# A change to a kernel

A Trainium2 kernel in raw Bass. Each change is traced through the code before it is run; then its result is given, and at the end why.

## The inputs

From the reference program:

~~~python
D_MODEL = 1024
BATCH = 1
SEQ = 256
DEPTH = 1
SSM_GROUP = 16
SSM_STATE = 64
SSM_WIDTH = D_MODEL // 2
SSM_GROUPS = SSM_WIDTH // SSM_GROUP
HEAD_DIM = 64
N_HEADS = D_MODEL // HEAD_DIM
N_KV = N_HEADS // 4
HPG = N_HEADS // N_KV
ATTN_WIDTH = N_HEADS * HEAD_DIM
KV_WIDTH = N_KV * HEAD_DIM
CMP_BLOCK = 32
CMP_STRIDE = 16
CMP_HIDDEN = 4 * HEAD_DIM
SLC_BLOCK = 64
SLC_TOPK = 16
WINDOW = 512
Q_CHUNK = 64
FORCED_SCORE = 1e4
IN_WIDTH = ATTN_WIDTH + 6 * KV_WIDTH + 3 * N_HEADS + SSM_WIDTH + 2 * D_MODEL
N_GROUPS = 4
EXP_PER_GROUP = 8
N_EXPERTS = N_GROUPS * EXP_PER_GROUP
TOPK_IN_GROUP = 2
D_EXPERT = D_MODEL // 4
MOE_BLOCK = 128
EPS = 1e-6
NEG = -1e30
GRID_W = 64
CTX_LEN = 256
NA_HEADS = 8
NA_WIN_R = 8
NA_WIN_C = 16
GQA_HEADS = 8
GQA_KV_HEADS = 2
Q_BLOCK = 128
ROPE_THETA = 10000.0
N_EXPERTS_2 = 32
TOP_K = 4
D_FF = D_MODEL
SWIGLU_LIMIT = 7.0
SWIGLU_ALPHA = 1.702
EXPERT_BLOCK = 128
NORM_EPS = 1e-6
NA_WIDTH = NA_HEADS * HEAD_DIM
IN_COLS = sum(IN_SPLITS)
def setup_inputs(seed=0):
    out = dict(first_inputs(seed))
    for name, value in second_inputs(seed + 1).items():
        if name != "x":
            out[name + "_2"] = value
    return out
def setup_inputs(seed=0):
    import zlib
    import numpy as np
    out = dict(_drawn_inputs(seed))
    spreads = {}
    factors = {'ada_b': 2.86,
     'norm1_g': 8.0,
     'ssm_lam_re': 8.0,
     'ssm_lam_im': 3.211,
     'ssm_log_dt': 3.302,
     'ssm_b_re': 4.525,
     'ssm_b_im': 6.224,
     'ssm_c_re': 5.281,
     'ssm_c_im': 4.282,
     'nsa_cmp_pos': 8.0,
     'norm2_g': 2.701,
     'moe_b_group': 8.0,
     'moe_b_expert': 7.041,
     'g_pre_mix_2': 2.766,
     'g_post_ffn_2': 4.008,
     'rpb_2': 4.691,
     'g_qnorm_2': 4.212,
     'g_knorm_2': 6.384,
     'b_router_2': 3.074,
     'b_gu_2': 8.0,
     'b_dn_2': 8.0}
    for name, (base, spread) in spreads.items():
        noise = np.random.default_rng([zlib.crc32(name.encode()), seed]).standard_normal(out[name].shape)
        drawn = base * np.exp(spread * noise) if base else spread * noise
        out[name] = __import__('jax').numpy.asarray(drawn.astype(out[name].dtype))
    for name, factor in factors.items():
        out[name] = (out[name] * factor).astype(out[name].dtype)
    return out
~~~

## The kernel

This version passes the check below. Parts that the changes do not touch are left out, as marked.

~~~python
from contextlib import ExitStack
import numpy as np
# ... lines 3 to 8 stand in the diff
AX = mybir.AxisListType
P = 128
T = 256
D = 1024
KD = D // P
TT = T // P
HD = 64
NCMP = 15
# ... lines 17 to 27 left out
CONST = {}
def constants():
    p = np.arange(P)
    parts = {}
    parts["ident"] = np.eye(P)
    parts["ones"] = np.ones((P, P))
    parts["causal"] = np.where(p[None, :] > p[:, None], NEG, 0.0)
    t = (np.arange(TT)[None, :] * P + p[:, None])
    end = np.arange(NCMP) * 16 + 31
    parts["cmpmask"] = np.where(end[None, None, :] <= t[:, :, None], 0.0, NEG).reshape(P, -1)
# ... lines 38 to 42 left out
    parts["time"] = np.broadcast_to(np.arange(T)[None, :], (P, T))
# ... lines 44 to 55 left out
    at, cols = 0, []
# ... lines 57 to 66 left out
    def mark(self, sem, key):
        name = self.names[id(sem)]
        assert (name, key) not in self.values, (name, key)
        self.n[name] = self.values[name, key] = self.n.get(name, 0) + 1
        return 1
    def nth(self, sem, key):
        return 1 if self.known is None else self.known[self.names[id(sem)], key]
def program(nc, A, const, out, known):
    counts = Counts(known)
    mark, nth = counts.mark, counts.nth
    with ExitStack() as ctx:
# ... lines 78 to 86 left out
        def cst(name, a=None, b=None):
            at, n = CONST[name]
            return K[:, at + (a or 0):at + (n if b is None else b)]
        ring = sb("ring", [P, RING, SLOT])
        xT = sb("xT", [P, KD, T])
        hT = sb("hT", [P, KD, 2 * T])
# ... lines 93 to 107 left out
        ps = ctx.enter_context(nc.psum_tensor("ps", [P, 8, 512], F32))
# ... lines 109 to 117 left out
        class Lay:
            def __init__(self, at=0):
                self.at = at
            def __call__(self, *shape):
                v = carve(self.at, *shape)
                self.at += int(np.prod(shape))
                return v
        L = Lay()
        qT = L(KD, T)
        kslc = L(4, T)
        kwin = L(4, T)
        vslc = L(TT, 256)
        vwin = L(TT, 256)
        gates = L(TT, 48)
        uT = L(4, T)
        kcT = L(60)
        vcN = L(4, HD)
        s_at = L.at
        kcmp = hN[:, 0, :].rearrange("p (g t) -> p g t", t=T)
        vcmp = hN[:, 1, :].rearrange("p (g t) -> p g t", t=T)
        bbT = L(2, 4, P)
        cT = L(2, 4, P)
        yT = L(4, T)
        fr = [L(T), L(T)]
        tabs = [L(2, T), L(2, T)]
        sa = L(2, T)
        sb_ = L(2, T)
        sw = L(2, T)
        sz = L(2, T)
        ss2 = [L(2, T), L(2, T)]
        hid = L(TT, P)
        small = L(24, 16)
        assert L.at <= ARENA, L.at
# ... lines 151 to 156 stand in the diff
        bR = carve(2048, 2, 256)
        bbuf = carve(2560, 2, 256)
        LA = Lay(s_at)
        Eb = [LA(1024), LA(1024)]
        PT = [LA(1024), LA(1024)]
        sgl = LA(2, 2, T)
        mgd = hN[:, :, :].rearrange("p a b -> p (a b)").rearrange("p (k t) -> p k t", t=T)
        yS = LA(4, T)
        oT = LA(KD, T)
# ... lines 166 to 176 left out
        at2 = L2.at
# ... lines 178 to 186 left out
        M = Lay()
# ... lines 188 to 196 left out
        glu = M(512)
# ... lines 198 to 218 left out
        def chunk(key, src, *shape):
            chunks.append((key, src, shape))
        def mod_chunk(g, k):
            w = A["ada_w" if g < 3 else "w_mod_2"][k * P:(k + 1) * P, (g % 3) * 2048:(g % 3 + 1) * 2048]
            chunk(("mod", g, k), w.rearrange("p (m c) -> p m c", c=512), 4, 512)
# ... lines 224 to 228 left out
        IN1 = [("u", 0, 2608), ("u", 1, 2864)] + [("q", c, c * 256) for c in range(4)] + \
              [("kcmp", 0, 1024), ("vcmp", 0, 1280), ("kslc", 0, 1536), ("kwin", 0, 2048),
               ("vslc", 0, 1792), ("vwin", 0, 2304)]
        for i, (n, c, at) in enumerate(IN1):
            chunk((n, c), wcols("w_in", at, at + 256), KD, 256)
            if i >= 1:
                mod_chunks(2 * i - 2, 2)
        chunk(("ng", 0), wcols("w_in", 2560, 2608), KD, 48)
        mod_chunks(22, 2)
        for kv in range(2):
            w = A["nsa_cmp_w1"][kv].rearrange("(c p) h -> p c h", p=P)
# ... lines 240 to 249 stand in the diff
        for c in range(4):
            chunk(("wo", c), wcols("w_out", c * 256, c * 256 + 256), KD, 256)
        n_front1 = len(chunks)
        moe1_at = n_front1
# ... lines 254 to 257 left out
        for n, c, at in IN2:
            chunk((n + "2", c), wcols("w_in_2", at, at + 256), KD, 256)
        for c in range(4):
            chunk(("ga2", c), wcols("w_in_2", 2304 + c * 256, 2560 + c * 256), KD, 256)
            chunk(("gb2", c), wcols("w_in_2", 3328 + c * 256, 3584 + c * 256), KD, 256)
            if c % 2 == 0:
                for x in "ab":
                    chunk(("oo" + x, c // 2), A["w_out_" + x + "_2"][:, c * 256:c * 256 + 512].rearrange("(k p) c -> p k c", p=P), 4, 512)
        for c in range(4):
            chunk(("w_o2", c), wcols("w_o_2", c * 256, c * 256 + 256), KD, 256)
        moe2_at = front2_at + len(chunks) - n1
        index = {}
        for i, (key, _, _) in enumerate(chunks):
# ... lines 271 to 276 left out
        def weights(eng, key):
            i = index[key]
            eng.wait_ge(full[i % RING], 16 * (i // RING + 1))
            return slot_ap(i, chunks[i if i < n1 else i - front2_at + n1][2])
# ... lines 281 to 289 left out
        xin = sem("x_in")
        filled = signal("psum_filled")
        emptied = signal("psum_emptied")
        vemptied = signal("psum_emptied_by_vector")
        madeV = signal("made_by_vector")
        madeA = signal("made_by_scalar")
# ... lines 296 to 299 left out
        S = {(n, kind): {x: sem(f"moe{n}_{kind}_{x}") for x in STEPS} for n in (1, 2) for kind in ("first", "more")}
# ... lines 301 to 315 left out
        def mm(*a, start, stop, **k):
            ins = nc.tensor.matmul(*a, start=start, stop=stop, **k)
            if pending[0] and start and not stop:
                ins.then_inc(freed, pending[0])
                pending[0] = 0
            return ins
# ... lines 322 to 347 left out
        for n, k in enumerate(("ssm_c_re", "ssm_c_im")):
            src = A[k].rearrange("g h p -> (g h) p").rearrange("(t q) p -> q t p", q=P)
            dst = cR[:, n, :].rearrange("p (t s c) -> p t s c", t=4, s=2)
# ... lines 351 to 363 left out
        def _(sp):
            sp.dma_start(K[:, :], const[:, :]).then_inc(xin, 16)
            sp.dma_start(hN[:, :, :], A["x"].rearrange("(a p) d -> p a d", p=P)).then_inc(xin, 16)
# ... lines 367 to 370 left out
            def load_moe1(group, wait):
# ... lines 372 to 382 left out
            for i in range(n1, len(chunks)):
                key, src, shape = chunks[i]
                at = index[key]
# ... lines 386 to 388 left out
                else:
                    sp.wait_ge(freed, n1 + at - RING - front2_at + 1)
                sp.dma_start(slot_ap(at, shape), src).then_inc(full[at % RING], 16)
# ... lines 392 to 416 left out
        def _(g):
            for dst, src in smalls:
                g.dma_start(dst, src).then_inc(tables_in, 16)
            g.wait_ge(madeA, nth(madeA, "cols"))
            for kv in range(2):
                g.wait_ge(emptied, nth(emptied, ("p1", 6 + kv)))
# ... lines 423 to 446 left out
        def _(pe):
            ident = cst("ident")
# ... lines 449 to 453 left out
            pe.wait_ge(xin, 32)
# ... lines 455 to 469 left out
            def modulation(g, k):
                w = weights(pe, ("mod", g, k))
                if k == 0 and g >= 1:
                    pe.wait_ge(emptied, nth(emptied, ("mod rows", g - 1)))
# ... lines 474 to 481 left out
            def turn_modulation(g):
                pe.wait_ge(emptied, nth(emptied, ("mod rows", g)))
                if g >= 1:
                    pe.wait_ge(vemptied if g == 1 else emptied, nth(vemptied if g == 1 else emptied, ("mod columns", g - 1)))
# ... lines 486 to 503 left out
            def take_bank():
                b = turn[0] % 2
                g = turn[0]
                if g >= 2:
                    pe.wait_ge(emptied, nth(emptied, ("p1", g - 2)))
# ... lines 509 to 527 left out
            def ssm_in(j):
                if j >= 2:
                    pe.wait_ge(vemptied, nth(vemptied, ("bu", j - 2)))
                elif j == 0:
                    pe.wait_ge(emptied, nth(emptied, "cT"))
# ... lines 533 to 552 left out
            def freeing(n=1):
                pending[0] += n
# ... lines 555 to 585 left out
            pe.wait_ge(emptied, nth(emptied, ("p1", turn[0] - 1)))
# ... lines 587 to 593 left out
            freeing(4)
# ... lines 595 to 606 left out
            for g in range(4):
                for m in range(2):
                    last = mm(ps[0:NCMP, 1, g * HD:(g + 1) * HD], hid[:, m, 64 + g * NCMP:64 + (g + 1) * NCMP], w2c[:, 1, m, :],
# ... lines 610 to 615 left out
            def seg(n, u):
                if n == 1:
                    g, tt, a = u
                    return (4, 16 if a == "cmp" else P * (tt + 1))
                return (2, 512)
            def scores(n, i, u):
                b = 2 * (i % 2)
                if i >= 2:
                    pe.wait_ge(madeA, nth(madeA, ("exp", n, i - 2)))
# ... lines 625 to 643 stand in the diff
                        q = (qaT if a == "na" else qbT)[64 * s:64 * s + 64, hp, tt * P:(tt + 1) * P]
                        kk = kaT[64 * s:64 * s + 64, hp, :] if a == "na" else kbT[64 * s:64 * s + 64, hp // 2, :]
                        o = ps[:, b + s, :]
                        last = mm(o, q, kk, start=True, stop=True)
                        if a == "na":
                            last = mm(o[:, 0:T], cst("mirror"), nab2[:, 2 * hp + s, :], start=False, stop=True, skip_group_check=True)
                last.then_inc(filled, mark(filled, ("S", n, i)))
            def turned(n, i, u):
# ... lines 652 to 655 left out
                ns, nk = seg(n, u)
                if nk == 16:
                    for s in range(ns):
                        last = nc.tensor.transpose(ps[0:NCMP, 4, s * P:(s + 1) * P], E_[:, s * 16:s * 16 + NCMP], ident)
                else:
                    for kb in range(nk // P):
                        for s in range(ns):
                            x = kb * ns + s
                            last = transpose(ps[:, 4 + x // 4, (x % 4) * P:(x % 4 + 1) * P], E_[:, s * nk + kb * P:s * nk + (kb + 1) * P])
                last.then_inc(filled, mark(filled, ("T", n, i)))
            def values(n, i, u):
                pe.wait_ge(madeA, nth(madeA, ("PT", n, i)))
                ns, nk = seg(n, u)
                pt = (PT if n == 1 else PT2)[i % 2].rearrange("p (k s q) -> p k s q", s=ns, q=P)
                if n == 1:
# ... lines 671 to 683 stand in the diff
                else:
                    a, hp, tt = u
                    if i >= 2:
                        pe.wait_ge(emptied, nth(emptied, ("O", n, i - 2)))
                    for par in range(2):
                        o = ps[64 * par:64 * par + 64, 6 + i % 2, 0:P]
                        for kb in range(4):
                            h = 2 * hp + par
# ... lines 692 to 697 stand in the diff
                turned(n, 0, units[0])
                for i, u in enumerate(units):
                    if i + 2 < len(units):
# ... lines 701 to 706 stand in the diff
            pe.wait_ge(madeA, nth(madeA, "kc"))
            pe.wait_ge(madeV, nth(madeV, "yD"))
            pe.wait_ge(emptied, nth(emptied, ("mod columns", 5)))
            attention(1, units1)
            w = weights(pe, ("glu", 0))
            for m in range(4):
                for k in range(4):
                    last = mm(ps[:, m // 2, (m % 2) * T:(m % 2 + 1) * T], w[:, k, m * P:(m + 1) * P], yS[:, k, :],
                              start=k == 0, stop=k == 3)
            last.then_inc(filled, mark(filled, "z"))
            freeing()
# ... lines 718 to 754 stand in the diff
                freeing()
            def moe_front(n, wr, nr, rbias):
                key = f"f{n}"
                sumsq(key, 0, hT[:, :, T:2 * T])
                pe.wait_ge(madeV, nth(madeV, "h" + key))
                for tt in range(TT):
                    for k in range(KD):
                        mm(ps[:, 5, tt * 64:tt * 64 + nr], hT[:, k, tt * P:(tt + 1) * P], wr[:, k, :], start=k == 0, stop=False)
                    last = mm(ps[:, 5, tt * 64:tt * 64 + nr], ones[0:1, :], rbias, start=False, stop=True)
                last.then_inc(filled, mark(filled, "logits" + key))
                for tt in range(TT):
                    for k in range(KD):
                        last = transpose(ps[:, 1 + tt * 2 + k // 4, (k % 4) * P:(k % 4 + 1) * P], hT[:, k, tt * P:(tt + 1) * P])
                last.then_inc(filled, mark(filled, "hN" + key))
                pe.wait_ge(madeV, nth(madeV, "chosen" + key))
                for tt in range(TT):
                    mm(ps[:, 5, 128 + tt * E:128 + (tt + 1) * E], cst("before"), Am[:, tt, :], start=True, stop=tt == 0)
# ... lines 772 to 959 left out
            def bank2():
                g = turn2[0]
                if g >= 4:
                    pe.wait_ge(emptied, nth(emptied, ("p2", g - 4)))
# ... lines 964 to 1008 left out
            pe.wait_ge(emptied, nth(emptied, "kbT"))
            pe.wait_ge(emptied, nth(emptied, ("p2", turn2[0] - 1)))
            pe.wait_ge(madeV, nth(madeV, ("bias", 0)))
            attention(2, units2)
            pe.wait_ge(emptied, nth(emptied, ("O", 2, len(units2) - 1)))
            for c in range(4):
# ... lines 1015 to 1025 left out
                for n in range(2):
                    for m in range(2):
                        mc = (c % 2) * 2 + m
# ... lines 1029 to 1056 left out
        def _(act_):
            a = nc.scalar.activation
            for dst, src in vectors:
                act_.dma_start(dst, src).then_inc(small_in, 16)
            def copy(dst, src, scale=1.0):
                return a(dst, src, ACT.Copy, scale=scale)
            def sqrt(key, dst):
                act_.wait_ge(madeV, nth(madeV, ("var", key)))
                a(dst, dst, ACT.Sqrt).then_inc(madeA, mark(madeA, ("std", key)))
            def square(key, src):
                a(hT[:, :, T:2 * T], src, ACT.Square).then_inc(madeA, mark(madeA, ("sq", key)))
# ... lines 1068 to 1077 left out
            act_.drain()
# ... lines 1079 to 1081 left out
            act_.drain()
            a(csil[:, :], cols[:, 0, 104:128], ACT.Sigmoid).then_inc(madeA, mark(madeA, "cols"))
# ... lines 1084 to 1089 left out
            def mod_rows(g):
                act_.wait_ge(filled, nth(filled, ("mod rows", g)))
                copy(mod_row.rearrange("p a b -> p (a b)"), ps[:, 3, :]).then_inc(emptied, mark(emptied, ("mod rows", g)))
            def mod_columns(g):
# ... lines 1094 to 1100 left out
                last.then_inc(emptied, mark(emptied, ("mod columns", g)))
# ... lines 1102 to 1115 left out
            def ssm_matrices():
# ... lines 1117 to 1119 left out
                last.then_inc(emptied, mark(emptied, "bbT"))
# ... lines 1121 to 1123 left out
                last.then_inc(emptied, mark(emptied, "cT"))
            turn = [0]
            nsin = [0]
            def take(fn):
                g = turn[0]
                act_.wait_ge(filled, nth(filled, ("p1", g)))
                fn(ps[:, g % 2, :]).then_inc(emptied, mark(emptied, ("p1", g)))
                turn[0] += 1
            def sines():
# ... lines 1133 to 1140 left out
                act_.drain()
# ... lines 1142 to 1144 left out
            for i, (n, c, _) in enumerate(IN1):
                if n in ("u", "q"):
                    dst = (uT if n == "u" else qT)[:, 2 * c:2 * c + 2, :]
                    take(lambda b: copy(dst, two(b), 0.125 if n == "q" else 1.0))
                elif n in ("kslc", "kwin"):
                    dst = kslc if n == "kslc" else kwin
# ... lines 1151 to 1181 left out
            copy(hid.rearrange("p a b -> p (a b)"), ps[:, 1, 0:256]).then_inc(madeA, mark(madeA, "hid"))
# ... lines 1183 to 1186 left out
            copy(vcN[0:NCMP, :, :].rearrange("p a b -> p (a b)"), ps[0:NCMP, 1, 0:256]).then_inc(madeA, mark(madeA, "kc"))
# ... lines 1188 to 1193 left out
            def seg(n, u):
                if n == 1:
                    g, tt, x = u
                    return (4, 16 if x == "cmp" else P * (tt + 1))
                return (2, 512)
            def exp(n, i, u):
# ... lines 1200 to 1202 left out
                ns, nk = seg(n, u)
                e_ = (Eb if n == 1 else E2)[i % 2]
                m = NCMP if nk == 16 else nk
                for s in range(ns):
                    bank, at = (2 * (i % 2) + s // 2, (s % 2) * nk) if n == 1 else (2 * (i % 2) + s, 0)
                    last = a(e_[:, s * nk:s * nk + m], ps[:, bank, at:at + m], ACT.Exp,
                             bias=stat[:, i % 2, s:s + 1], accum_out=stat[:, i % 2, 4 + s:5 + s])
                last.then_inc(madeA, mark(madeA, ("exp", n, i)))
            def turned(n, i, u):
                act_.wait_ge(filled, nth(filled, ("T", n, i)))
                ns, nk = seg(n, u)
                pt = (PT if n == 1 else PT2)[i % 2]
                if nk == 16:
                    last = copy(pt[0:NCMP, 0:4 * P], ps[0:NCMP, 4, :])
                else:
                    w = ns * nk
                    last = copy(pt[:, 0:w], ps[:, 4:6, :].rearrange("p a b -> p (a b)")[:, 0:w])
                last.then_inc(madeA, mark(madeA, ("PT", n, i)))
            def outs(n, i, u):
                if n == 1:
# ... lines 1223 to 1225 left out
                    act_.wait_ge(filled, nth(filled, ("O", n, i)))
                    last = copy(oT[:, 2 * g:2 * g + 2, tt * P:(tt + 1) * P], ps[:, 6, 0:2 * P].rearrange("p (a b) -> p a b", a=2))
                else:
                    x, hp, tt = u
# ... lines 1230 to 1235 stand in the diff
                turned(n, 0, units[0])
# ... lines 1237 to 1242 stand in the diff
            def sigmoids(key, c, prev):
                act_.wait_ge(filled, nth(filled, (key, c)))
                if c >= 1:
                    act_.wait_ge(madeV, nth(madeV, (prev, c - 1)))
                for n in range(2):
                    last = a(sgl[:, n, :, :].rearrange("p a b -> p (a b)"), ps[:, 2 + n, :], ACT.Sigmoid)
                last.then_inc(madeA, mark(madeA, ("sgl", key, c)))
            def moe_front(key, do_square=True):
# ... lines 1251 to 1255 left out
                for tt in range(TT):
                    for q in range(2):
                        if key == "f1":
                            last = copy(hN[:, tt, :].rearrange("t (k p) -> t k p", p=P)[:, :, q * 64:(q + 1) * 64],
                                        ps[:, 1 + tt * 2 + q, :].rearrange("t (p k) -> t k p", k=KD))
                        else:
                            last = copy(hN[:, tt, q * 512:(q + 1) * 512], ps[:, 1 + tt * 2 + q, :])
# ... lines 1263 to 1269 left out
            def moe(n):
                s, x = S[n, "first"], S[n, "more"]
                w = 512 if n == 2 else 256
                def block_of(s, q, onehotT):
                    act_.wait_ge(s["glu"], q)
                    a(sg[:, 0:w], glu[:, 0:w], ACT.Sigmoid, scale=1.702 if n == 2 else 1.0).then_inc(s["sig"], 1)
                    act_.wait_ge(s["turned"], q)
                    copy(actT.rearrange("p a b -> p (a b)")[:, 0:w], ps[:, 3, 0:w]).then_inc(s["actT"], 1)
                    act_.wait_ge(s["spreadT"], q)
                    copy(onehotT, ps[:, 3, T:2 * T] if n == 1 else ps[:, 1, 0:T]).then_inc(s["spread"], 1)
                run_experts(act_, n, lambda it, u, e, q, b: block_of(x, q + 1, ohtM),
                            lambda it, u, e: block_of(s, e + 1, ohtF[u % 2]))
# ... lines 1282 to 1291 stand in the diff
            square("fin", xT[:, :, :])
            sqrt("fin", rstd[:, 0:T])
            act_.wait_ge(madeV, nth(madeV, "x2"))
            square("n2", xT[:, :, :])
            sqrt("n2", rstd[:, 0:T])
            act_.wait_ge(filled, nth(filled, "ctx"))
            for tt in range(TT):
                for q in range(2):
                    last = copy(hT[:, 4 * q:4 * q + 4, T + tt * P:T + (tt + 1) * P], ps[:, 1 + tt * 2 + q, :].rearrange("p (k t) -> p k t", t=P))
            act_.drain()
            a(mgd, hT[:, :, T:2 * T], ACT.Square).then_inc(madeA, mark(madeA, ("sq", "ctx")))
            sqrt("ctx", rstd[:, T:2 * T])
            turn2 = [0]
            def take2(fn):
                g = turn2[0]
                act_.wait_ge(filled, nth(filled, ("p2", g)))
                fn(ps[:, g % 4, :]).then_inc(emptied, mark(emptied, ("p2", g)))
                turn2[0] += 1
            for h in range(2):
                def kv_b(b):
                    copy(kbN[:, 2 * h:2 * h + 2, :], two(b)[:, :, 0:P])
                    return copy(vbN[:, 2 * h:2 * h + 2, :], two(b)[:, :, P:2 * P])
                take2(kv_b)
            for c in range(2):
                take2(lambda b: copy(qbN[:, :, c * 256:(c + 1) * 256], two(b)))
            sqrt("heads", rn[:, 0:24])
            for m in range(4):
                take2(lambda b: copy(kaT[:, m, :], b))
            for c in range(2):
                for h in range(2):
                    take2(lambda b: copy(vN[:, 2 * h:2 * h + 2, c * 256:(c + 1) * 256], two(b)))
            for c in range(2):
                take2(lambda b: copy(qaT[:, 2 * c:2 * c + 2, :], two(b), 0.125))
            act_.wait_ge(filled, nth(filled, "qbT"))
            for n in range(2):
                last = copy(qbT[:, 2 * n:2 * n + 2, :], two(ps[:, 4 + n, :]), 0.125)
# ... lines 1328 to 1331 left out
            copy(kbT[0:64, 1, :], ps[0:64, 7, :]).then_inc(emptied, mark(emptied, "kbT"))
# ... lines 1333 to 1335 left out
            for c in range(4):
                act_.wait_ge(filled, nth(filled, ("y2", c)))
                copy(o2[:, 2 * c:2 * c + 2, :], two(ps[:, 4 + c, :]))
                last = a(hT[:, 2 * c:2 * c + 2, T:2 * T], two(ps[:, 4 + c, :]), ACT.Square)
# ... lines 1340 to 1344 left out
            for c in range(4):
                copy(o2[:, 2 * c:2 * c + 2, :], two(ps[:, 4 + c, :]))
                last = a(hT[:, 2 * c:2 * c + 2, T:2 * T], two(ps[:, 4 + c, :]), ACT.Square)
# ... lines 1348 to 1350 left out
            for tt in range(TT):
                for q in range(2):
                    last = copy(hN[:, tt, q * 512:(q + 1) * 512], ps[:, 1 + tt * 2 + q, :])
            last.then_inc(madeA, mark(madeA, "out"))
        @block.vector
        def _(v):
            V = nc.vector
            tt_, ts, stt = V.tensor_tensor, V.tensor_scalar, V.scalar_tensor_tensor
            def B(x, n):
                return x[:, :, None].broadcast_to([P, x.shape[1], n])
            def over(x, n):
                return x[:, None, :].broadcast_to([P, n, x.shape[1]])
            def rms(key, bank, dst, n=D):
                v.wait_ge(filled, nth(filled, ("ss", key)))
                ts(dst, ps[:, bank, 0:T], 1.0 / n, EPS, ALU.mult, ALU.add).then_inc(madeV, mark(madeV, ("var", key)))
                v.wait_ge(madeA, nth(madeA, ("std", key)))
                V.reciprocal(dst, dst)
                v.drain()
            def modulate(dst, src, r, gs, sh, key):
                for k in range(KD):
                    last = stt(dst[:, k, :], src[:, k, :], gs[:, k:k + 1], r, ALU.mult, ALU.mult)
                if sh is not None:
                    v.drain()
                    for k in range(KD):
# ... lines 1375 to 1380 stand in the diff
            v.wait_ge(madeA, nth(madeA, "cols"))
            tt_(csil[:, :], csil[:, :], cols[:, 0, 104:128], ALU.mult)
            v.drain()
            V.tensor_copy(cpad[:, :, 0:3], csil.rearrange("p (r k) -> p k r", k=KD)).then_inc(madeV, mark(madeV, "csil"))
            rms("n1", 5, rstd[:, 0:T])
            tt_(hT[:, :, 0:T], xT[:, :, :], over(rstd[:, 0:T], KD), ALU.mult)
# ... lines 1387 to 1389 left out
            def step(ins):
                v.drain()
# ... lines 1392 to 1419 left out
            v.drain()
            stt(gain[:, 0, :], mod1[:, 8:16], 1.0, cols[:, 0, 48:56], ALU.add, ALU.mult).then_inc(madeV, mark(madeV, "gain1"))
            v.drain()
# ... lines 1423 to 1443 left out
            def fraction(j):
# ... lines 1445 to 1449 left out
                stt(f, cst("time"), th, f, ALU.mult, ALU.subtract).then_inc(madeV, mark(madeV, ("fr", j)))
            fraction(0)
            fraction(1)
            for j in range(16):
# ... lines 1454 to 1463 left out
                v.drain()
# ... lines 1465 to 1488 left out
            def maxima(n, i, u):
                v.wait_ge(filled, nth(filled, ("S", n, i)))
                ns, nk = seg(n, u)
                sc = ps[:, 2 * (i % 2):2 * (i % 2) + 2, 0:ns * nk // 2].rearrange("p a (s k) -> p a s k", k=nk)
                m = NCMP if nk == 16 else nk
                dst = stat[:, i % 2, 0:ns].rearrange("p (a s) -> p a s", a=2)
                V.tensor_reduce(dst, sc[:, :, :, 0:m], AX.X, ALU.max, negate=True).then_inc(madeV, mark(madeV, ("mx", n, i)))
            def normalise(n, i, u):
                v.wait_ge(madeA, nth(madeA, ("exp", n, i)))
                ns, nk = seg(n, u)
# ... lines 1499 to 1501 left out
                if n == 1:
                    g, tt, x = u
                    at = ("cmp", "slc", "win").index(x) * 16 + 4 * g
                    c2 = c.rearrange("p (par half) -> p par half", par=2)
                    step(tt_(c2, c2, gates[:, tt, at:at + 4].rearrange("p (half par) -> p par half", par=2), ALU.mult))
                    if x == "cmp":
                        step(ts(c, c, cst("cmprow", tt, tt + 1), None, ALU.mult))
                e_ = view((Eb if n == 1 else E2)[i % 2], ns, nk)
                m = NCMP if nk == 16 else nk
                tt_(e_, e_, B(c, m), ALU.mult).then_inc(madeV, mark(madeV, ("P", n, i)))
            def bias(tt):
                v.wait_ge(bias_in[tt], 256)
                x = nab2[:, :, :].rearrange("p h (r c) -> p (h r) c", c=64)
                tt_(x, x, over(cst("namask"), 32), ALU.add).then_inc(madeV, mark(madeV, ("bias", tt)))
            def attention(n, units):
                maxima(n, 0, units[0])
                maxima(n, 1, units[1])
                normalise(n, 0, units[0])
                for i, u in enumerate(units):
                    if i + 1 < len(units):
                        normalise(n, i + 1, units[i + 1])
                    if n == 2 and i == 6:
                        bias(1)
                    if i + 2 < len(units):
                        maxima(n, i + 2, units[i + 2])
            v.wait_ge(emptied, nth(emptied, ("p1", 12)))
            attention(1, units1)
            def merge(key, gkey, out_key):
                for c in range(4):
                    v.wait_ge(madeA, nth(madeA, ("sgl", gkey, c)))
                    v.wait_ge(filled, nth(filled, (key, c)))
                    for n in range(2):
                        s_ = sgl[:, n, :, :].rearrange("p a b -> p (a b)")
                        tt_(s_, ps[:, n, :], s_, ALU.mult)
# ... lines 1536 to 1548 stand in the diff
                    k = 2 * c + m
                    last = stt(xT[:, k, :], ps[:, 4 + c, m * T:(m + 1) * T], mod1[:, 16 + k:17 + k], xT[:, k, :], ALU.mult, ALU.add)
            last.then_inc(madeV, mark(madeV, "xf1"))
            def top(scores, n, kth, chosen, a1, a2):
                x = a1[:, 0:n * n].rearrange("p (i j) -> p i j", j=n)
                y = a2[:, 0:n * n].rearrange("p (i j) -> p i j", j=n)
                mine, other = B(scores, n), over(scores, n)
                idx = cst("time", 0, n)
# ... lines 1557 to 1563 left out
            def top_experts(scores, kth, chosen, tt):
# ... lines 1565 to 1571 left out
                step(V.tensor_tensor_scan(cum, cst("ones", 0, E), eq, 0.0, ALU.mult, ALU.add))
# ... lines 1573 to 1575 left out
            def moe_front(key, gs, sh, nr):
                rms(key, 0, rstd[:, 0:T])
                modulate(hT[:, :, 0:T], xT[:, :, :], rstd[:, 0:T], gs, sh, "h" + key)
# ... lines 1579 to 1637 left out
            def moe(n):
# ... lines 1639 to 1663 left out
                def xs_out(s, dst):
                    V.tensor_copy(dst.rearrange("p a b -> p (a b)"), ps[:, 0, :]).then_inc(s["xs"], 1)
# ... lines 1666 to 1669 left out
                def ys_out(s, dst, dst1):
# ... lines 1671 to 1673 left out
                    else:
                        V.tensor_copy(dst, ps[:, 3, :]).then_inc(s["ys"], 1)
                def select(dst, e):
                    V.tensor_copy(dst, cst("ident")[:, bass.ds(e, 1)].broadcast_to([P, SLOTS[2]]))
                def units(s, q):
                    v.wait_ge(s["hidden"], q)
                    if n == 1:
                        V.tensor_copy(glu[:, 0:w], ps[:, 1, 0:w]).then_inc(s["glu"], 1)
                        v.drain()
                        tt_(lin[:, 0:w], ps[:, 1, w:2 * w], glu[:, 0:w], ALU.mult)
                    else:
                        ts(glu, ps[:, 1, :], 7.0, None, ALU.min).then_inc(s["glu"], 1)
                        ts(lin, ps[:, 2, :], 7.0, -7.0, ALU.min, ALU.max)
                        v.drain()
                        stt(lin, lin, 1.0, glu, ALU.add, ALU.mult)
                    v.drain()
# ... lines 1690 to 1735 left out
            v.drain()
# ... lines 1737 to 1740 left out
            v.wait_ge(emptied, nth(emptied, ("p2", 3)))
# ... lines 1742 to 1754 left out
            for x, x1, x2, nh in ((qbN, qt1, qt2, 8), (kbN, kt1, qt2, 2)):
                for tt in range(TT):
# ... lines 1757 to 1763 left out
                    v.drain()
# ... lines 1765 to 1802 left out
        A = {name: nc.dram_tensor(f"in_{name}_dram", shape, F32, kind="ExternalInput").ap()
             for name, shape in shapes.items()}
# ... lines 1805 to 1809 left out
~~~

## The check

Each version is built for the chip and then run in the instruction-level simulator with its race detector on. The run must end, and the outputs must be finite and agree with the reference within bounds. A version can fail by a data race, a semaphore race, a deadlock, NaN or inf, wrong values, a read of memory that it has not written, or a refusal by the build. The simulator fills memory that was never written with NaN and refuses most reads of bytes that still belong to an earlier tile. The race detector takes semaphore waits and drains, with what follows from them, as order. Queue order serves between TensorE's matmuls and transposes, except in the row-tile case below; on another engine it does not order a compute instruction's write after an earlier compute instruction's read, whatever the distance. It also counts as data races, when nothing orders them, two engines on one PSUM bank and 32-partition quadrant, reads included; two matmuls from different row tiles of one tiling mode into one bank and quadrant; and two Pool instructions in which different Q7 cores both read or both write the same 16 partitions, the cores being counted from each operand's start partition. A wait on an engine's compute instruction covers its earlier compute instructions. Most reads of SBUF or PSUM bytes last written under another tensor's name are refused, padding included.

## Change 1, to the kernel above

~~~diff
--- before.py
+++ after.py
@@ -3,6 +3,7 @@
 import concourse.bass as bass
 from concourse import mybir
 F32 = mybir.dt.float32
+BF16 = mybir.dt.bfloat16
 I32 = mybir.dt.int32
 ALU = mybir.AluOpType
 ACT = mybir.ActivationFunctionType
@@ -151,6 +152,8 @@
         cpad = L(KD, 32)
         hidR = L(256)
         mod_row = L(4, P)
+        low = L(144).bitcast(BF16)
+        ident16, causal16, cmpmask16 = low[:, 0:P], low[:, P:2 * P], low[:, 2 * P:2 * P + TT * NCMP]
         blocks = [[hT[:, 4 * kv + c // 4, T + (c % 4) * 64:T + (c % 4 + 1) * 64] for c in range(16)] for kv in range(2)]
         bd = carve(0, 2, 4 * P)
         cR = carve(1024, 2, 4 * P)
@@ -240,10 +243,11 @@
             for c in range(2):
                 chunk(("cw1", kv, c), w[:, 8 * c:8 * c + 8, :], 8, 256)
         mod_chunks(24, 16)
-        chunk(("glu", 0), A["ssm_w_glu"].rearrange("(k p) c -> p k c", p=P), 4, 512)
         for c in range(4):
             chunk(("mga", c), wcols("w_in", 3120 + c * 256, 3376 + c * 256), KD, 256)
             chunk(("mgs", c), wcols("w_in", 4144 + c * 256, 4400 + c * 256), KD, 256)
+        chunk(("glu", 0), A["ssm_w_glu"].rearrange("(k p) c -> p k c", p=P), 4, 512)
+        for c in range(4):
             chunk(("no", c), wcols("nsa_w_o", c * 256, c * 256 + 256), KD, 256)
             if c % 2 == 0:
                 chunk(("so", c // 2), A["ssm_w_o"][:, c * 256:c * 256 + 512].rearrange("(k p) c -> p k c", p=P), 4, 512)
@@ -625,19 +629,23 @@
                 if n == 1:
                     g, tt, a = u
                     nk = seg(1, u)[1]
-                    for s in range(4):
-                        par, half = s // 2, s % 2
-                        hb = 64 * par
-                        q = qT[hb:hb + 64, 2 * g + half, tt * P:(tt + 1) * P]
-                        o = ps[:, b + par, half * nk:(half + 1) * nk]
-                        if a == "cmp":
-                            o = o[:, 0:NCMP]
-                            mm(o, q, kcT[hb:hb + 64, g * NCMP:(g + 1) * NCMP], start=True, stop=False)
-                            last = mm(o, ident, cst("cmpmask", tt * NCMP, (tt + 1) * NCMP), start=False, stop=True)
-                        else:
-                            kk = (kslc if a == "slc" else kwin)[hb:hb + 64, g, 0:nk]
-                            mm(o, q, kk, start=True, stop=True)
-                            last = mm(o[:, nk - P:nk], ident, cst("causal"), start=False, stop=True, skip_group_check=True)
+                    if a == "cmp":
+                        mask, at, w = cmpmask16[:, tt * NCMP:(tt + 1) * NCMP], 0, NCMP
+                    else:
+                        mask, at, w = causal16, nk - P, P
+                    for par in range(2):
+                        o = ps[:, b + par, 0:2 * nk].rearrange("p (h k) -> p h k", h=2)[:, :, at:at + w]
+                        mm(o, ident16, mask[:, None, :].broadcast_to([P, 2, w]), start=True, stop=False, skip_group_check=True)
+                    for half in range(2):
+                        for par in range(2):
+                            hb = 64 * par
+                            q = qT[hb:hb + 64, 2 * g + half, tt * P:(tt + 1) * P]
+                            o = ps[:, b + par, half * nk:(half + 1) * nk]
+                            if a == "cmp":
+                                kk = kcT[hb:hb + 64, g * NCMP:(g + 1) * NCMP]
+                            else:
+                                kk = (kslc if a == "slc" else kwin)[hb:hb + 64, g, 0:nk]
+                            last = mm(o[:, 0:NCMP] if a == "cmp" else o, q, kk, start=False, stop=half == 1, skip_group_check=True)
                 else:
                     a, hp, tt = u
                     for s in range(2):
@@ -671,13 +679,13 @@
                     g, tt, a = u
                     if a == "cmp" and i >= 3:
                         pe.wait_ge(emptied, nth(emptied, ("O", n, i - 1)))
-                    for par in range(2):
-                        o = ps[64 * par:64 * par + 64, 6, 0:2 * P]
-                        if a == "cmp":
-                            last = mm(o, vcN[0:NCMP, g, :], pt[0:NCMP, 0, 2 * par:2 * par + 2, :], start=True, stop=False, skip_group_check=True)
-                        else:
-                            v = vslc if a == "slc" else vwin
-                            for kb in range(nk // P):
+                    for kb in range(1 if a == "cmp" else nk // P):
+                        for par in range(2):
+                            o = ps[64 * par:64 * par + 64, 6, 0:2 * P]
+                            if a == "cmp":
+                                last = mm(o, vcN[0:NCMP, g, :], pt[0:NCMP, 0, 2 * par:2 * par + 2, :], start=True, stop=False, skip_group_check=True)
+                            else:
+                                v = vslc if a == "slc" else vwin
                                 last = mm(o, v[:, kb, g * HD:(g + 1) * HD], pt[:, kb, 2 * par:2 * par + 2, :], start=False,
                                           stop=a == "win" and kb == nk // P - 1, skip_group_check=True)
                     last.then_inc(filled, mark(filled, ("O", n, i)))
@@ -692,6 +700,19 @@
                             v = vN[:, kb, h * HD:(h + 1) * HD] if a == "na" else vbN[:, kb, (hp // 2) * HD:(hp // 2 + 1) * HD]
                             last = mm(o, v, pt[:, kb, par, :], start=kb == 0, stop=kb == 3)
                     last.then_inc(filled, mark(filled, ("O", n, i)))
+            gate_at = [0, None]
+            def gate_products(n):
+                for i in range(gate_at[0], gate_at[0] + n):
+                    group, m, k = i // (2 * KD), i // KD % 2, i % KD
+                    if i % (2 * KD) == 0:
+                        gate_at[1] = weights(pe, (("mga", "mgs")[group % 2], group // 2))
+                        if group >= 1:
+                            pe.wait_ge(emptied, nth(emptied, ("gate", group - 1)))
+                    last = mm(ps[:, 7, m * T:(m + 1) * T], gate_at[1][:, k, m * P:(m + 1) * P], hT[:, k, 0:T], start=k == 0, stop=k == KD - 1)
+                    if i % (2 * KD) == 2 * KD - 1:
+                        last.then_inc(filled, mark(filled, ("gate", group)))
+                        freeing()
+                gate_at[0] += n
             def attention(n, units):
                 scores(n, 0, units[0])
                 scores(n, 1, units[1])
@@ -701,6 +722,8 @@
                         if n == 2 and units[i + 2] == ("na", 0, 1):
                             pe.wait_ge(madeV, nth(madeV, ("bias", 1)))
                         scores(n, i + 2, units[i + 2])
+                    if n == 1:
+                        gate_products(128 * (i + 1) // len(units) - 128 * i // len(units))
                     if i + 1 < len(units):
                         turned(n, i + 1, units[i + 1])
                     values(n, i, u)
@@ -718,37 +741,32 @@
             pe.wait_ge(emptied, nth(emptied, ("O", 1, len(units1) - 1)))
             so = None
             for c in range(4):
-                if c >= 1:
-                    pe.wait_ge(madeV, nth(madeV, ("mgd", c - 1)))
+                b = 2 * ((c + 1) % 2)
+                if c >= 2:
+                    pe.wait_ge(madeV, nth(madeV, ("mgd", c - 2)))
                 if c % 2 == 0:
                     so = weights(pe, ("so", c // 2))
-                for n, key in enumerate(("mga", "mgs")):
-                    w = weights(pe, (key, c))
-                    for m in range(2):
-                        for k in range(KD):
-                            last = mm(ps[:, 2 + n, m * T:(m + 1) * T], w[:, k, m * P:(m + 1) * P], hT[:, k, 0:T],
-                                      start=k == 0, stop=k == KD - 1)
-                last.then_inc(filled, mark(filled, ("gates", c)))
-                if c == 0:
-                    pe.wait_ge(madeV, nth(madeV, "yS"))
                 w = weights(pe, ("no", c))
                 for m in range(2):
                     for k in range(KD):
-                        last = mm(ps[:, 0, m * T:(m + 1) * T], w[:, k, m * P:(m + 1) * P], oT[:, k, :],
+                        last = mm(ps[:, b, m * T:(m + 1) * T], w[:, k, m * P:(m + 1) * P], oT[:, k, :],
                                   start=k == 0, stop=k == KD - 1)
+                if c == 0:
+                    pe.wait_ge(madeV, nth(madeV, "yS"))
                 for m in range(2):
                     mc = (c % 2) * 2 + m
                     for k in range(4):
-                        last = mm(ps[:, 1, m * T:(m + 1) * T], so[:, k, mc * P:(mc + 1) * P], yS[:, k, :],
+                        last = mm(ps[:, b + 1, m * T:(m + 1) * T], so[:, k, mc * P:(mc + 1) * P], yS[:, k, :],
                                   start=k == 0, stop=k == 3)
                 last.then_inc(filled, mark(filled, ("branch", c)))
-                freeing(3 if c % 2 == 0 else 4)
+                freeing(1 if c % 2 == 0 else 2)
+            pe.wait_ge(madeV, nth(madeV, ("mgd", 2)))
             for c in range(4):
-                if c == 0:
-                    pe.wait_ge(madeV, nth(madeV, ("mgd", 3)))
                 w = weights(pe, ("wo", c))
                 for m in range(2):
                     for k in range(KD):
+                        if c == 0 and m == 0 and k == 6:
+                            pe.wait_ge(madeV, nth(madeV, ("mgd", 3)))
                         last = mm(ps[:, 4 + c, m * T:(m + 1) * T], w[:, k, m * P:(m + 1) * P], mgd[:, k, :],
                                   start=k == 0, stop=k == KD - 1)
                 last.then_inc(filled, mark(filled, ("tm", c)))
@@ -1230,6 +1248,16 @@
                     act_.wait_ge(filled, nth(filled, ("O", n, i)))
                     last = copy(o2[:, (0 if x == "na" else 4) + hp, tt * P:(tt + 1) * P], ps[:, 6 + i % 2, 0:P])
                 last.then_inc(emptied, mark(emptied, ("O", n, i)))
+            gate_at = [0]
+            def gate_products(n):
+                for i in range(gate_at[0], gate_at[0] + n):
+                    if i % (2 * KD) == 2 * KD - 1:
+                        group = i // (2 * KD)
+                        c, x = group // 2, group % 2
+                        act_.wait_ge(filled, nth(filled, ("gate", group)))
+                        dst = mgd[:, 2 * c:2 * c + 2, :] if x == 0 else hT[:, 2 * c:2 * c + 2, T:2 * T]
+                        copy(dst, ps[:, 7, :].rearrange("p (m t) -> p m t", t=T)).then_inc(emptied, mark(emptied, ("gate", group)))
+                gate_at[0] += n
             def attention(n, units):
                 exp(n, 0, units[0])
                 exp(n, 1, units[1])
@@ -1237,6 +1265,8 @@
                 for i, u in enumerate(units):
                     if i + 2 < len(units):
                         exp(n, i + 2, units[i + 2])
+                    if n == 1:
+                        gate_products(128 * (i + 1) // len(units) - 128 * i // len(units))
                     if i + 1 < len(units):
                         turned(n, i + 1, units[i + 1])
                     outs(n, i, u)
@@ -1282,10 +1312,10 @@
             attention(1, units1)
             act_.wait_ge(filled, nth(filled, "z"))
             for m in range(2):
-                last = a(mgd[:, 2 * m:2 * m + 2, :].rearrange("p a b -> p (a b)"), ps[:, m, :], ACT.Sigmoid)
+                last = a(sgl[:, m, :, :].rearrange("p a b -> p (a b)"), ps[:, m, :], ACT.Sigmoid)
             last.then_inc(madeA, mark(madeA, "ysig"))
-            for c in range(4):
-                sigmoids("gates", c, "mgd")
+            a(mgd[:, :, :], mgd[:, :, :], ACT.Sigmoid)
+            a(hT[:, :, T:2 * T], hT[:, :, T:2 * T], ACT.Sigmoid).then_inc(madeA, mark(madeA, "sgl"))
             moe_front("f1")
             moe(1)
             act_.wait_ge(madeV, nth(madeV, "moe1 out"))
@@ -1375,6 +1405,10 @@
                         last = ts(dst[:, k, :], dst[:, k, :], sh[:, k:k + 1], None, ALU.add)
                 last.then_inc(madeV, mark(madeV, key))
             V.memset(cpad, 0.0)
+            v.wait_ge(xin, 32)
+            V.tensor_copy(ident16, cst("ident"))
+            V.tensor_copy(causal16, cst("causal"))
+            V.tensor_copy(cmpmask16, cst("cmpmask"))
             v.wait_ge(small_in, SMALL)
             V.tensor_copy(packs[32:48, 2, :].rearrange("p (s c) -> p s c", s=2),
                                      dt2[32:48, :, None].broadcast_to([16, 2, 64])).then_inc(madeV, mark(madeV, "dt rows"))
@@ -1536,13 +1570,21 @@
                     v.drain()
                     tt_(mgd[:, 2 * c:2 * c + 2, :], sgl[:, 0, :, :], sgl[:, 1, :, :], ALU.add).then_inc(madeV, mark(madeV, (out_key, c)))
             v.wait_ge(madeA, nth(madeA, "ysig"))
-            tt_(yS, yS, mgd[:, 0:4, :], ALU.mult).then_inc(madeV, mark(madeV, "yS"))
+            tt_(yS, yS, sgl.rearrange("p a b c -> p (a b) c"), ALU.mult).then_inc(madeV, mark(madeV, "yS"))
             tt_(mod1[:, 16:48], mod1[:, 16:48], cols[:, 0, 16:48], ALU.add)
             tt_(mod2[:, :, :], mod2[:, :, :], B(cols[:, 1, 0:48], 2), ALU.add)
             v.drain()
             stt(gain[:, 1, :], mod1[:, 32:40], 1.0, cols[:, 0, 56:64], ALU.add, ALU.mult)
             v.drain()
-            merge("branch", "gates", "mgd")
+            v.wait_ge(madeA, nth(madeA, "sgl"))
+            for c in range(4):
+                v.wait_ge(filled, nth(filled, ("branch", c)))
+                b = 2 * ((c + 1) % 2)
+                for n, x in ((0, mgd[:, 2 * c:2 * c + 2, :]), (1, hT[:, 2 * c:2 * c + 2, T:2 * T])):
+                    tt_(x, ps[:, b + n, :].rearrange("p (m t) -> p m t", t=T), x, ALU.mult)
+                v.drain()
+                x = mgd[:, 2 * c:2 * c + 2, :]
+                tt_(x, x, hT[:, 2 * c:2 * c + 2, T:2 * T], ALU.add).then_inc(madeV, mark(madeV, ("mgd", c)))
             for c in range(4):
                 v.wait_ge(filled, nth(filled, ("tm", c)))
                 for m in range(2):
~~~

### Trace

1. The hunks in order.
- `BF16` is named.
- `low = L(144).bitcast(BF16)` adds arena views `ident16`, `causal16`, `cmpmask16`.
- The chunk order changes: mga/mgs for all c, then glu, then no/so.
- PE scores: masks now come first, with bf16 operands, into banks b and b+1.
- PE values: the kb and par loops are swapped, bank 6.
- PE `gate_products`: bank 7, `filled`/`emptied` keys `("gate", g)`, `freeing()`.
- PE attention: the call to it when n is 1.
- PE tail: branches alternate banks 2,3 and 0,1; the mgd waits and the `freeing` counts change.
- Scalar `gate_products`: bank 7 to `mgd` or `hT[..., T:2T]`, plus its call.
- Scalar tail: ysig goes to `sgl`, then two in-place sigmoids.
- Vector: bf16 constants are built; yS reads `sgl`; a merge loop runs over `mgd` and `hT`.

2. Size of `low`: 144 fp32 give 288 bf16, and 128+128+30 = 286 are used. Does the attention overlay reach it? From `s_at`, L takes 1024+1024+1024+512+1024+2048+1024+256+384 = 8320, then 256+256+512 for `cpad`, `hidR`, `mod_row`, so `low` starts at s_at+9344. The printed LA items take 2048+2048+1024+1024+2048 = 8192. They do not meet it. ARENA and lines 166 to 176 are left out, and the growth is 576 bytes.

3. Who writes the bf16 constants? Vector does, after `v.wait_ge(xin, 32)`, which covers the K load. PE first reads them in attention 1, after `pe.wait_ge(madeV, nth(madeV, "yD"))`, a later Vector increment that covers the copies. -1e30 is finite in bf16. This closes.

4. Chunk ring. Consumption is mga0, mgs0, ... mgs3, glu, then no0, so0, no1 and the same for c = 2, 3. Frees: 8 by gates, 1 by z, then 1, 2, 1, 2. After c=0 one free stands for no0; after c=1 two more cover so0 and no1. The total is 15; before it was 1+3+4+3+4 = 15. The counts agree.

5. Score accumulation. For slc with tt=1: nk=256, at=128, w=128, and the mask output is columns 128:256 and 384:512 of bank b+par. The Trainium skill's PSUM page says `first_mm` clears the whole bank's bits on the quadrants the matmul writes, and a matmul without it adds where a bit is set and overwrites elsewhere. The half 0 matmul over 0:256 overwrites 0:128 and adds on 128:256; half 1 does the same on 256:512. For tt=0, nk=128 and every column adds. For cmp, the mask takes 15 of each 16 columns and the products take the same 15. The values are right.

6. Could row tiles collide? par 0 uses rows 0 to 63 into bank b, par 1 rows 64 to 127 into b+1, so the 64-row tiles never share a bank. The mask matmul uses all 128 rows, another tiling mode. `last` is the final par 1 product and PE completes matmuls in order. This closes. Bank reuse still waits on `("exp", n, i - 2)`.

7. Values. For cmp, par 0 clears quadrants 0-1 of bank 6 and par 1 clears 2-3. Later units accumulate with start False. Interleaving par changes neither sum. Bank 7 matmuls do not touch bank 6 bits.

8. Gate pacing. units1 has to be 4·2·3 = 24 for the g, tt, x loops. Unit 0 runs products 0-4, unit 1 5-9, unit 2 10-15; group 0 ends there. Unit 3 starts group 1 with a wait on gate 0. Unit 11 ends at 63, closing group 3. Unit 23 runs 122-127 and closes group 7. Deadlock? Scalar copies gate 0 in its unit 2 after exp(4), whose scores PE issued before those products. No cycle.

9. Destinations during attention. `mgd` is `hN`, formerly kcmp/vcmp; `hT[..., T:2T]` held `blocks`. The first gate copy waits on a PE increment that comes after `("kc")`, hence after the compression matmuls that read the blocks. Those readers are covered.

10. Tail banks. Branch 0 uses banks 2,3; exp 23 finished before PT 23, on which PE waited. Branch 1 uses banks 0,1, where z stood; PE waited for `"yS"` in c=0, and yS follows ysig. c=2 waits mgd 0, c=3 waits mgd 1. The wo loop waits mgd 2, and mgd 3 at k=6, exactly where `mgd[:, 6:8]` begins. tm 3 writes bank 7 after mgd 3, which follows `"sgl"` and so the gate 7 copy. This closes.

11. Scalar: are the gate copies ordered before the in-place sigmoids that read them? For `a(mgd[:, :, :], mgd[:, :, :], ACT.Sigmoid)` the last writer is the gate 6 copy. PE waits `("gate", 6)` before group 7, and Scalar waits `filled ("gate", 7)` afterwards. All four mga copies are therefore ordered through PE and back.

12. For `a(hT[:, :, T:2 * T], hT[:, :, T:2 * T], ACT.Sigmoid)` the last writer is the gate 7 copy into `hT[:, 6:8, T:2T]`, issued in unit 23. After it Scalar does outs(23), waiting `filled ("O", 1, 23)`, then waits `filled "z"`, then issues two ysig activations, the mgd sigmoid and the hT sigmoid. Does either wait imply the copy completed? PE after the group 7 products runs values(23), whose wait is `("PT", 1, 23)`. Scalar made that in unit 22 via turned(23), before the gate 7 copy. PE then waits only for the glu weights before z. Its wait on `emptied ("O", 1, 23)`, which would cover the copy, stands after `last.then_inc(filled, mark(filled, "z"))`. So z proves nothing about the copy.

13. Could a drain close it? `copy` is a bare activation, and none of the lines from the gate copy to the sigmoid is a drain; lines 1223 to 1225 inside outs are left out, and they precede the `("O", n, i)` wait. The three lines have to unpack u and skip units other than win, since g and tt are used after them. The same kernel puts `act_.drain()` between its copies into hT and the ctx Square that reads them. The Trainium skill's Vector page measured stale same-engine reads, a ScalarE accumulator output among them, and says queue order is no visibility fence. It also says an intervening Vector op removed the staleness there, but off TensorE the detector takes only waits and drains, with what follows from them, as order. The gate 7 write against the sigmoid's read and write is unordered.

14. Vector's merge: it waits `"sgl"`, multiplies, drains, then adds. yS reads `sgl` after ysig with matching [P,4,T] shapes. Later squares into hT follow Vector's xf1. Nothing else shows.

15. Weighing: masks, ring counts and banks hold. The one fault is the hT sigmoid after the gate 7 copy, with no wait chain and no drain, on every schedule. It should be reported as a data race on SBUF. The remaining doubt is the left-out lines in outs and how the detector treats a Scalar read several instructions after the write.

Verdict before the run: it fails with a data race (chance of passing: 14 in 100).

### Result

The version failed with a data race.

~~~text
RaceCondition: Single-core race (core 0)
READ(hT) without proper synchronization with prior op WRITE(hT) which is Activation instruction #265, but this READ is only synchronized with Activation instructions through #264.
Prior Instruction I-4832 : ACT Activation wait:S[psum_filled]>=144 out=[dt.float32@hT_set+3328:[[4096, 128], [512, 2], [1, 256]]] in=[dt.float32@ps_set+3584:[[4096, 128], [1, 512]], 0, 1, 0] func=ActivationFunctionType.Copy  update:S[psum_emptied]++1
Current Instruction I-4839 : ACT Activation out=[dt.float32@hT_set+256:[[4096, 128], [512, 8], [1, 256]]] in=[dt.float32@hT_set+256:[[4096, 128], [512, 8], [1, 256]], 0, 1, 0] func=ActivationFunctionType.Sigmoid  update:S[made_by_scalar]++1
~~~

## Trying a fix

Steps 12 and 13 found it. Prior I-4832, Activation #265, is the gate 7 copy from `ps` bank 7 into `hT[:, 6:8, T:2 * T]`; current I-4839 is the in-place `hT` sigmoid, ordered only through #264. A completion point on Scalar between them is missing.

~~~diff
--- before.py
+++ after.py
@@ -1315,4 +1315,5 @@
                 last = a(sgl[:, m, :, :].rearrange("p a b -> p (a b)"), ps[:, m, :], ACT.Sigmoid)
             last.then_inc(madeA, mark(madeA, "ysig"))
+            act_.drain()
             a(mgd[:, :, :], mgd[:, :, :], ACT.Sigmoid)
             a(hT[:, :, T:2 * T], hT[:, :, T:2 * T], ACT.Sigmoid).then_inc(madeA, mark(madeA, "sgl"))
~~~

The drain follows every gate copy and precedes both in-place sigmoids, so the reads and writes of `mgd` and `hT` there are ordered. It adds no wait on another engine, no mark and no space, and `ysig` is signalled before it. The merge reads only after `sgl`, and steps 4 and 10 found the chunk and bank order whole. What remains is a fault in the tail or the expert stage that this stop hid, which seems unlikely. Chance of passing: 88 in 100.

The patched version passed the check.

The run confirms that the drain is enough for this check; the patched version was not run on a chip. It cures the fault. It stands before the `mgd` sigmoid, whose gate copies step 11 found ordered already, so it also holds that sigmoid until the two `"ysig"` activations have completed. A drain just before the `hT` sigmoid was not tried. No part of the change is given up.

## Why change 1 failed

The check's stated rule decides: waits and drains, with what follows from them, are order, and a Scalar instruction's place in its queue is not. Before the change these lines needed no order between one Scalar write and a later Scalar read, because the in-place sigmoids did not exist: `sigmoids` read PSUM behind `filled` and wrote `sgl`.

Whether a chip would be harmed is open. The Trainium skill's Vector page measures stale reads between consecutive same-engine operations, one ScalarE accumulator case included, and a single intervening Vector operation removed them. Here the last `outs` copy, two `"ysig"` sigmoids and the `mgd` sigmoid intervene.

The trace in hindsight. The verdict was right. Step 12 decided it, with step 13 finding no drain.

One statement in step 13 is false: the page "says queue order is no visibility fence". It says that of the per-operation pipeline DRAIN, "not a data-visibility fence".

Step 13 also guessed at the left-out lines in `outs`; the message settles that no wait there covers the copy, and settles the doubt about several intervening instructions. Recounted, 8320, 9344, 8192, the 15 frees and products 122 to 127 hold. Step 15 named one fault, and the patched version showed no second.

To carry over. When a change moves a PSUM evacuation into a loop and adds a later pass on the same engine over its results, trace the last copy separately: the reuse wait that orders each earlier copy has no successor there. Look for a drain before the pass, or for a wait that can only be met once that copy has completed; the wait for `"z"` stands between them here and does not cover it.
